# A change to a kernel

A Trainium2 kernel in raw Bass. Each change is traced through the code before it is run; then its result is given, and at the end why.

## The inputs

From the reference program:

~~~python
D_MODEL = 1024
BATCH = 1
SEQ = 512
DEPTH = 2
N_A = DEPTH // 2
N_B = DEPTH - N_A
RET_HEADS = 4
RET_QK_DIM = D_MODEL // RET_HEADS
RET_V_DIM = 2 * RET_QK_DIM
RET_V_TOTAL = RET_HEADS * RET_V_DIM
RET_CHUNK = 128
A_IN_WIDTH = 2 * D_MODEL + 2 * RET_V_TOTAL
SWA_HEAD_DIM = 64
SWA_Q_HEADS = D_MODEL // SWA_HEAD_DIM
SWA_KV_HEADS = SWA_Q_HEADS // 8
SWA_GROUP = SWA_Q_HEADS // SWA_KV_HEADS
SWA_Q_WIDTH = SWA_Q_HEADS * SWA_HEAD_DIM
KV_WIDTH = SWA_KV_HEADS * SWA_HEAD_DIM
WINDOW = 128
BLOCK = 128
REL_BUCKETS = 32
REL_MAX_DIST = 128
EPS = 1e-6
DEPTH_2 = 1
D_MIX = D_MODEL
MLA_HEADS = 4
MLA_NOPE = 128
MLA_ROPE = 64
MLA_QK = MLA_NOPE + MLA_ROPE
MLA_V = 128
MLA_Q_LORA = 384
MLA_KV_LORA = 256
DIFF_HEADS = 4
DIFF_DQK = 64
DIFF_DV = 2 * DIFF_DQK
IN_MLA = MLA_Q_LORA + MLA_KV_LORA + MLA_ROPE
IN_DIFF_Q = DIFF_HEADS * 2 * DIFF_DQK
IN_DIFF_V = DIFF_HEADS * DIFF_DV
IN_COLS = IN_MLA + 2 * IN_DIFF_Q + IN_DIFF_V
ROPE_THETA = 10000.0
Q_BLOCK = 128
RMS_EPS = 1e-6
def setup_inputs(seed=0):
    out = dict(first_inputs(seed))
    for name, value in second_inputs(seed + 1).items():
        if name != "x":
            out[name + "_2"] = value
    return out
def setup_inputs(seed=0):
    import zlib
    import numpy as np
    out = dict(_drawn_inputs(seed))
    spreads = {}
    factors = {'kv_norm_g': 8.0,
     'k_norm_g': 8.0,
     'b_norm_g': 8.0,
     'b_q_norm_g': 8.0,
     'b_sinks': 6.701,
     'ada_b_2': 4.533,
     'norm1_g_2': 8.0,
     'mla_q_lat_g_2': 22.472,
     'mla_w_q_up_2': 5.953,
     'mla_kv_lat_g_2': 24.598,
     'mla_w_kv_up_2': 3.583,
     'mla_q_g_2': 25.12,
     'mla_k_g_2': 8.0,
     'diff_q_g_2': 64.0,
     'diff_k_g_2': 64.0,
     'diff_lq1_2': 64.0,
     'diff_lk1_2': 64.0,
     'diff_lq2_2': 200.0,
     'diff_lk2_2': 8.0,
     'diff_subln_g_2': 200.0,
     'norm2_g_2': 8.0,
     'peer_w_q_2': 3.006,
     'peer_sub_keys_2': 3.026,
     'peer_u_2': 3.343,
     'peer_v_2': 3.0}
    for name, (base, spread) in spreads.items():
        noise = np.random.default_rng([zlib.crc32(name.encode()), seed]).standard_normal(out[name].shape)
        drawn = base * np.exp(spread * noise) if base else spread * noise
        out[name] = __import__('jax').numpy.asarray(drawn.astype(out[name].dtype))
    for name, factor in factors.items():
        out[name] = (out[name] * factor).astype(out[name].dtype)
    return out
~~~

## The kernel

This version passes the check below. Parts that the changes do not touch are left out, as marked.

~~~python
from collections import namedtuple
from contextlib import ExitStack
import numpy as np
import concourse.bass as bass
from concourse import mybir
F32 = mybir.dt.float32
U32 = mybir.dt.uint32
F32R = mybir.dt.float32r
F16 = mybir.dt.float16
ALU = mybir.AluOpType
ACT = mybir.ActivationFunctionType
AX = mybir.AxisListType
P = 128
T = 512
NT = T // P
D = 1024
KD = D // P
# ... lines 18 to 21 left out
SWA_H, SWA_D, SWA_KV = 16, 64, 2
# ... lines 23 to 28 left out
MLA_H, NOPE, ROPE = 4, 128, 64
# ... lines 30 to 43 left out
RSTEPS = STEPS // REGIONS
# ... lines 45 to 47 left out
GATE_SCALE = 2.0 ** 15
# ... lines 49 to 58 left out
HIGHEST = 3.0e38
# ... lines 60 to 68 left out
for _name, _n in (("a_g", KD), ("kv_g", KD), ("b_g", KD), ("n1_g", KD), ("n2_g", KD), ("c", KD),
# ... lines 70 to 81 left out
ADA_IN_A = 8
# ... lines 83 to 109 left out
def plan_jobs():
# ... lines 111 to 114 left out
    for n in range(12):
        for i in range(4):
            jobs.add("a_in", n, i)
        if ADA_LAG <= n < ADA_IN_A + ADA_LAG:
# ... lines 119 to 128 left out
    jobs.add("ada", ADA_IN_A)
    for half in range(2):
        for t in range(NT):
            jobs.add("a_out", half, t)
        for n in (1,) if half == 0 else (2, 3):
            jobs.add("ada", ADA_IN_A + n)
    for k in range(KD):
        jobs.add("xT_b", k)
    for t in range(NT):
        jobs.add("kv", t)
# ... lines 139 to 261 left out
def network(nc, ins, out):
# ... lines 263 to 282 left out
    for n in range(1, 12):
        pieces += mixed(a_in[n], ada_w[n - ADA_LAG]) if ADA_LAG <= n < ADA_IN_A + ADA_LAG else a_in[n]
    for n in range(4):
        pieces += mixed(cut(("a_out", n), ins["a_w_out"][n], BANK, 2, "split", ("a_out", n // 2, NT - 1) if n % 2 else None),
                        ada_w[ADA_IN_A + n])
    pieces += cut(("kv", 0), ins["w_kv"], 256, 4, "plain", ("kv", NT - 1))
# ... lines 289 to 306 left out
    counted = {piece.name: n + 1 for n, piece in enumerate([x for x in splits if x.last is None])}
    with ExitStack() as ctx:
# ... lines 309 to 312 left out
        def sem(name):
            return ctx.enter_context(nc.semaphore(name))
# ... lines 315 to 342 left out
        ps = ctx.enter_context(nc.psum_tensor("ps", [P, NB, BANK], F32))
# ... lines 344 to 357 left out
        def col(name, k=0, n=1):
            at = COLS[name][0] + k
            return cols[:, at:at + n]
# ... lines 361 to 368 left out
        o_hi = {"a_out": parts("o_hi_a", "work", 0, RET_K, T), "b_out": parts("o_hi_b", "work", 12288, KD, T),
                "c_out": parts("o_hi_c", "work", 0, KD, T)}
        o_lo = {"a_out": parts("o_lo_a", "work", 8192, RET_K, T), "b_out": parts("o_lo_b", "work", 16384, KD, T),
# ... lines 372 to 382 left out
        b_kvT, b_qT, b_xn, b_qn = W(0, KD, T), W(0, KD, T), W(16384, NT, D), W(8192, NT, D)
# ... lines 384 to 429 left out
        e_sum = kept[7][:, 0:GATHERED * PEER_H].rearrange("p (h u) -> p h u", u=GATHERED)
        e_inv = kept[7][:, 16:16 + GATHERED * PEER_H].rearrange("p (h u) -> p h u", u=GATHERED)
        r_y = [tables[:, 0:D], hT[:, 0:4, 0:GATHERED * P]]
        LateRanking = namedtuple("LateRanking", "rank eq sums sel")
        def late_places(place):
            def Y(at, *dims):
                n = int(np.prod(dims))
                v = place[:, at:at + n]
                return v.rearrange("p (a b) -> p a b", b=dims[-1]) if len(dims) == 2 else \
                    v.rearrange("p (a b c) -> p a b c", b=dims[1], c=dims[2]) if len(dims) == 3 else v
            n, k = GATHERED, GATHERED * TOPK
            return LateRanking(
                rank=Ranking(
                    scr=Y(0, 2 * n, NKEYS), cand=Y(512, n, SUMS), cscr=Y(784, n, SUMS), eq=None,
                    v=Y(1056, 2, n, TOPK), idxf=Y(1120, 2, n, TOPK), idx=Y(1184, 2, n, TOPK).bitcast(U32),
                    pos=Y(1248, 3, k).bitcast(U32), posf=Y(1344, 2, k), past=Y(1408, k)),
                eq=[Y(0, k, TOPK), Y(512, k, TOPK)], sums=Y(1440, n, TOPK), sel=Y(1472, 2, n, TOPK))
        late = [late_places(W(14336, 2048))] + [late_places(ring[:, 10240:12288])] * (PEER_H - 1)
        d_h2 = tables[:, 2048:4096].rearrange("p (t d) -> p t d", d=D)
        grid = W(0, RSTEPS, RSTEPS, PAIR * BATCH).rearrange("p x y (j t) -> p x y j t", t=BATCH)
        u_ring, v_ring = W(16384, 2, PAIR, KD, P), W(20480, 2, PAIR, D)
        twins = lambda v: v.bitcast(F16).rearrange("p (g n t) -> p g n t", g=BATCH // TWIN, t=TWIN)
        wide_iota = consts[:, 0:NKEYS * TWIN // 2].bitcast(F16).rearrange("p (i t) -> p i t", t=TWIN)
        hot_i = [twins(ring[:, 8192 + b * 1024:8192 + (b + 1) * 1024]) for b in range(2)]
        hot_j = [[twins(v) for v in vs] for vs in ((ysum[:, 0:256], ysum[:, 256:512]), (spare[:, 0:256], spare[:, 256:512]))]
        g_rest = spare[:, 0:DT]
        experts = [W(8192 + r * 2 * D, 2 * D) for r in range(4)] + \
                  [ring[:, r * 2 * D:(r + 1) * 2 * D] for r in (2, 3, 0, 1)]
        quarters = lambda v: v.rearrange("p (a b) -> p a b", b=GATHERED * P)
        row_v = [[v[:, D:2 * D] for v in experts], [quarters(v[:, D:2 * D]) for v in experts]]
        bank_full = [sem(f"bank_full{b}") for b in range(NB)]
        bank_free = [sem(f"bank_free{b}") for b in range(NB)]
        piece_loaded = [sem(f"piece_loaded{s}") for s in range(NPIECE)]
        w_high = sem("w_high")
# ... lines 464 to 469 stand in the diff
        x_loaded = [sem(f"x_loaded{t}") for t in range(NT)]
        const_loaded = sem("const_loaded")
        ret_loaded = sem("ret_loaded")
        row_loaded = sem("row_loaded")
        gate_bias = sem("gate_bias")
        bias_kept = sem("bias_kept")
        bias_loaded = sem("bias_loaded")
        made = sem("made")
        sq_done = sem("sq_done")
        ms_done = sem("ms_done")
        rr_done = sem("rr_done")
        xn_done = sem("xn_done")
        silu_c = sem("silu_c")
        ada_step = sem("ada_step")
        mod_done = sem("mod_done")
        qk_tmp = sem("qk_tmp")
        qk_done = sem("qk_done")
        z_sq = sem("z_sq")
        z_ms = sem("z_ms")
        z_r = sem("z_r")
        bias_done = sem("bias_done")
        k_sq = sem("k_sq")
        k_ss = sem("k_ss")
        k_ms = sem("k_ms")
        k_r = sem("k_r")
        k_n = sem("k_n")
        hn_sq = sem("hn_sq")
        hn_ss = sem("hn_ss")
        hn_ms = sem("hn_ms")
        hn_r = sem("hn_r")
        kvl_scaled = sem("kvl_scaled")
        sw_s = sem("sw_s")
        sw_m = sem("sw_m")
        sw_d = sem("sw_d")
# ... lines 504 to 557 left out
        def full(eng, *key):
            b, use = jobs(*key)
            eng.wait_ge(bank_full[b], use + 1)
            return ps[:, b, :]
# ... lines 562 to 566 left out
        def raw(*name):
            c = place[name]
            n = pieces[c].src.shape[1]
            at = c % NPIECE * PIECE
            return ring[:, at:at + n].rearrange("p (k c) -> p k c", k=pieces[c].kt)
# ... lines 572 to 578 left out
        def used(eng, piece):
            if piece.last is None:
# ... lines 581 to 587 left out
        def _(sp):
# ... lines 589 to 593 left out
            for c, piece in enumerate(pieces):
# ... lines 595 to 611 left out
                if name == ("a_out", 1, 0):
# ... lines 613 to 649 left out
        def _(pe):
            opened = [0]
            def start(*key):
                assert jobs.number[key] == opened[0], key
                opened[0] += 1
                b, use = jobs(*key)
                if use:
                    pe.wait_ge(bank_free[b], use)
                return ps[:, b, :]
            def end(mm, *key):
                mm.then_inc(bank_full[jobs(*key)[0]], 1)
            def transposes(key, src, ready=None):
                o = start(*key)
                for t in range(NT):
                    s = src(t)
                    if ready is not None:
                        ready(t)
                    mm = pe.transpose(o[0:s.shape[1], t * P:(t + 1) * P], s, ident[:])
                end(mm, *key)
            def stream_transposes(name, xn, n):
                def one(k, t):
                    mm = pe.transpose(ps[:, jobs(name, k)[0], t * P:(t + 1) * P], xn[:, t, k * P:(k + 1) * P], ident[:])
                    if t == NT - 1:
                        end(mm, name, k)
# ... lines 674 to 682 left out
            def project(keys_, names, x, tokens, width, tile_major=0, ready=[lambda k: None] * 2, order=range(4),
# ... lines 684 to 708 left out
                for name, ks in steps[:major]:
                    pe.wait_ge(w_split, split_at[name] + 1)
                    for i in range(4):
                        mm = one(i, name, ks)
                        if name == names[-1]:
                            end(mm, *keys_[i])
                    if name in counted:
                        mm.then_inc(w_used, 1)
                for i in order if tile_major else ():
                    ahead(i)
                    for name, ks in steps[major:]:
# ... lines 720 to 722 left out
                        if name == names[-1]:
                            end(mm, *keys_[i])
                        elif i == order[-1]:
                            mm.then_inc(w_used, 1)
            def tokens_by_features(key, lhsT, w, kt, c0, width, t, ready=None):
                o = start(*key)
                for k in range(kt):
                    if ready is not None and t == 0:
                        drained(pe, ready, k)
                    mm = pe.matmul(o[:, 0:width], lhsT[:, k, t * P:(t + 1) * P], w(k)[:, c0:c0 + width],
                                   start=(k == 0), stop=(k == kt - 1))
                end(mm, *key)
# ... lines 735 to 742 left out
            def ada(n):
# ... lines 744 to 753 left out
                end(mm, "ada", n)
# ... lines 755 to 758 left out
            end(pe.matmul(o[0:SWA_H, 0:384], bias_w, bias_hot, start=True, stop=True), "bias", 0)
            pe.wait_ge(made, 1)
            for n in range(12):
                project([("a_in", n, i) for i in range(4)], [("a_in", n, p) for p in range(4)],
                        (x_hi, x_lo["a"], 0), n >= RET_H, BANK,
                        ready=[lambda k: pe.wait_ge(x_high, k + 1), lambda k: drained(pe, "xT_a", k)])
                if ADA_LAG <= n < ADA_IN_A + ADA_LAG:
                    ada(n - ADA_LAG)
            for h in range(RET_H + 1):
                if h < RET_H:
                    pe.wait_ge(qk_done, 4 * (h + 1))
                    for j in range(NT):
                        o = start("ret_s", h, j)
                        for e in range(2):
                            mm = pe.matmul(o[:, 0:T - j * P], a_k[:, h, e, j * P:(j + 1) * P],
                                           a_q[:, h, e, j * P:T], start=(e == 0), stop=(e == 1))
                        end(mm, "ret_s", h, j)
                if h >= 1:
                    g = h - 1
                    for t in range(NT):
                        drained(pe, "a_in", RET_H + g, t)
                    for i in range(NT):
                        drained(pe, "ret_s", g, i)
                        o = start("ret_o", g, i)
                        for j in range(i + 1):
                            mm = pe.matmul(o, a_sT[:, g % 2, j, (i - j) * P:(i - j + 1) * P],
                                           a_v[:, j, g * BANK:(g + 1) * BANK], start=(j == 0), stop=(j == i))
                        end(mm, "ret_o", g, i)
            for f in range(RET_K):
                transposes(("zT_a", f), lambda t: a_z[:, t, f * P:(f + 1) * P],
                           lambda t: drained(pe, "ret_o", f // 4, t))
            ada(ADA_IN_A)
            output("a_out", "zT_a", 2, 0, ((ADA_IN_A + 1,), (ADA_IN_A + 2, ADA_IN_A + 3)))
            stream_transposes("xT_b", b_xn, 1)
# ... lines 793 to 799 stand in the diff
            def swa_scores(v, i):
                n, g = v // SWA_KV, v % SWA_KV
                k0, w0 = max(n - 1, 0) * P, P if n == 0 else 0
                if n == 0:
                    drained(pe, "kT", g)
                    for half in range(2):
                        drained(pe, "qT", SWA_JOBS * g + i + half)
                os = [start("swa_s", v, i + half) for half in range(2)]
                for m in range(2):
                    for half in range(2):
                        rows_ = slice(half * SWA_D, (half + 1) * SWA_D)
                        mm = pe.matmul(os[half][:, m * SWA_W + w0:(m + 1) * SWA_W],
                                       b_qT[rows_, SWA_JOBS * g + i + m, n * P:(n + 1) * P],
                                       b_kT[rows_, g, k0:(n + 1) * P], start=True, stop=True)
                        if m == 1:
                            end(mm, "swa_s", v, i + half)
            def swa_turned(v, i):
                o = start("swa_pT", v, i)
                pe.wait_ge(sw_pn, v + 1)
                for m in range(2):
                    for kt in range(1 if v < SWA_KV else 0, 2):
                        c = (2 * m + kt) * P
                        mm = pe.transpose(o[:, c:c + P], b_s[v % 4][:, 2 * i + m, kt * P:(kt + 1) * P], ident[:])
                end(mm, "swa_pT", v, i)
            def swa_output(q):
                for half in range(2):
                    o = start("swa_o", q, half)
                    for g in range(SWA_KV):
                        for i in range(2 * half, 2 * half + 2):
                            drained(pe, "swa_pT", SWA_KV * q + g, i)
                    for kt in range(1 if q == 0 else 0, 2):
                        for g in range(SWA_KV):
                            pT = b_pT[(SWA_KV * q + g) % SWA_BUFFERS]
                            mm = pe.matmul(o[g * SWA_D:(g + 1) * SWA_D, :],
# ... lines 834 to 836 left out
                    end(mm, "swa_o", q, half)
# ... lines 838 to 884 left out
            q_w = lambda k: raw("q_up", 0, k)[:, 0, :]
            kv_w = lambda k: raw("kv_up", 0, k)[:, 0, :]
            for t in range(NT):
                tokens_by_features(("q_nope", t), c_qlT, q_w, 3, 0, 512, t)
                tokens_by_features(("q_rope", t), c_qlT, q_w, 3, 512, 256, t)
# ... lines 890 to 895 left out
            for n in range(n_units + ATT_LAG):
                if n < n_units:
                    kind, h, i = att_units[n]
                    q, N = slice(i * P, (i + 1) * P), (i + 1) * P
                    if kind == "m":
# ... lines 901 to 907 left out
                        end(mm, "att_s", n, 0)
                    else:
# ... lines 910 to 912 left out
                        for c in range(2):
                            rows_ = slice(c * ROPE, (c + 1) * ROPE)
                            mm = pe.matmul(os[c][:, 0:N], c_qdT[rows_, h, q], c_kdT[rows_, h, 0:N], start=True, stop=True)
                            end(mm, "att_s", n, c)
# ... lines 917 to 921 left out
                if n < NT:
                    tokens_by_features(("k_nope", n), c_kvlT, kv_w, 2, 0, 512, n)
                    tokens_by_features(("v_up", n), c_kvlT, kv_w, 2, 512, 512, n)
# ... lines 925 to 933 left out
                if ATT_PT <= n < n_units + ATT_PT:
# ... lines 935 to 944 left out
                    end(mm, "att_pT", m)
                if n >= ATT_LAG:
# ... lines 947 to 957 left out
                    end(mm, "att_o", m)
# ... lines 959 to 964 left out
            def part_transposes(name, tiles, ready):
                for j in range(KD // 2):
# ... lines 967 to 972 left out
                    end(mm, name, j)
# ... lines 974 to 977 left out
            def query(name, piece, f, tokens, ks):
                w = raw(piece, f, 0)
# ... lines 980 to 987 left out
                if ks[-1] == KD - 1:
                    end(mm, name, f)
            def key_scores(queries, name, g, buf):
# ... lines 991 to 995 left out
                end(mm, name, g)
# ... lines 997 to 1005 left out
            for i in range(GATHERED * 2):
# ... lines 1007 to 1012 left out
                end(mm, "h2", i)
# ... lines 1014 to 1017 left out
            def table(i, src):
# ... lines 1019 to 1022 left out
                end(mm, "pairs", i)
# ... lines 1024 to 1076 left out
                if m < U_FIRST:
                    query("pqL", "pql", f, LATE, ALL[half * 4:half * 4 + 4])
                    if half == 1:
                        key_scores("pqL", "peer_l", f - 1, f - 1)
                elif m < U_FIRST + 4 * PAIR:
                    if m == U_FIRST:
                        key_scores("pqL", "peer_l", f - 1, f - 1)
                    n, j = divmod((m - U_FIRST) // 2, PAIR)
                    dense_u(n, 16, range(j, j + 1), ALL[half * 4:half * 4 + 4])
            for b in range(4):
                pe.wait_ge(bank_free[b], jobs.uses[b])
            for n in range(2):
                dense_v(n, n, 16, first=n == 0)
                dense_u(n, 32, range(0, 1))
                spread_gates(n + RSTEPS, n)
                dense_u(n, 32, range(1, PAIR))
            for q in range(REGIONS):
                with pe.Fori(q == 0, RSTEPS // 2 - (q == REGIONS - 1)) as turn:
                    for s in range(2):
                        n = turn * 2 + (q * RSTEPS + s)
                        dense_v(n, s, (turn + q * RSTEPS // 2) * 16 + 16)
                        dense_u(s, (turn + q * RSTEPS // 2) * 16 + 32, range(0, 1))
                        if q + 1 < REGIONS:
                            spread_gates(n + RSTEPS, s)
                        dense_u(s, (turn + q * RSTEPS // 2) * 16 + 32, range(1, PAIR))
            dense_v(STEPS - 2, STEPS % 2, STEPS // 2 * 16)
            last_dense_v(STEPS - 1, 1 - STEPS % 2, STEPS // 2 * 16)
        @block.vector
        def _(dve):
            def stream_norm(n, xn, t, turn=None):
                dve.wait_ge(rr_done, NT * n + (t if turn is None else turn) + 1)
                dve.tensor_scalar(xn[:, t, :], xres[:, t, :], stat[:, 2, t:t + 1], None, ALU.mult).then_inc(xn_done, 1)
            def gate_columns():
                dve.wait_ge(gate_bias, 16)
# ... lines 1111 to 1117 stand in the diff
                    for t in range(NT):
                        if half == 1 and t >= 2:
                            stream_norm(n, xn, t - 2)
                        if name == "a_out" and half == 0 and t == 0:
                            dve.wait_ge(x_again, 16 * NT)
                        o = full(dve, name, half, t)
                        x = xres[:, t, half * BANK:(half + 1) * BANK]
                        if gate is None:
                            taken(dve.tensor_tensor(x, x, o, ALU.add), name, half, t)
                        else:
                            i = half * NT + t
                            dve.tensor_tensor(tmp[:, i % 2, :], o, gate[:, half * BANK:(half + 1) * BANK],
                                              ALU.mult).then_inc(out_tmp, 1)
# ... lines 1131 to 1136 stand in the diff
                if n >= 2:
                    full(dve, "ada", n - 2)
                for k in range(KD):
                    if k % 2 == 0:
                        arrived(dve, "ada", n, k // 2)
                    w = raw("ada", n, k // 2)[:, k % 2, :]
                    if k == 0:
                        dve.tensor_scalar(y[:], w, csil[:, k:k + 1], None, ALU.mult).then_inc(ada_step, 1)
                    else:
                        dve.wait_ge(ada_step, KD * n + k)
                        dve.scalar_tensor_tensor(y[:], w, csil[:, k:k + 1], y[:],
                                                 ALU.mult, ALU.add).then_inc(ada_step, 1)
            def ada_out(n):
                part, half = ADA_ORDER[n] // 2, ADA_ORDER[n] % 2
                o = full(dve, "ada", n)
                if part in (2, 5):
                    g = gates[:, part // 3, half * BANK:(half + 1) * BANK]
                    taken(dve.tensor_tensor(g, o, g, ALU.add), "ada", n)
                else:
                    taken(dve.tensor_tensor(modcol[:, part, half * 4:half * 4 + 4], o[:, 0:4],
                                            col("ada_b", part * KD + half * 4, 4), ALU.add), "ada", n)
            for t in range(NT):
                stream_norm(0, a_xn, t)
            dve.wait_ge(const_loaded, 32)
            for k in range(KD):
                o = full(dve, "xT_a", k)
                dve.wait_ge(x_high, k + 1)
                taken(dve.scalar_tensor_tensor(x_lo["a"][:, k, :], o, col("a_g", k), x_hi[:, k, :], ALU.mult,
                                               ALU.subtract), "xT_a", k)
            o = full(dve, "bias", 0)
            dve.wait_ge(row_loaded, 16 * 7)
            dve.tensor_tensor(bias_mask, o[0:SWA_H, 0:384], bias_mask, ALU.add).then_inc(bias_done, 1)
            dve.wait_ge(bias_done, 1)
            taken(dve.tensor_scalar(bias_mask, bias_mask, float(SWA_D ** 0.5), None, ALU.mult), "bias", 0)
            dve.wait_ge(silu_c, 1)
            dve.wait_ge(ret_loaded, 32)
            for n in range(12):
# ... lines 1174 to 1184 left out
                        taken(dve.tensor_tensor(dst[:, n, 1, :], o, cos, ALU.mult), "a_in", n, 2 * i + 1)
                        taken(dve.tensor_tensor(tmp[:, 1, :], e, sin, ALU.mult), "a_in", n, 2 * i)
                        dve.wait_ge(qk_tmp, 2 * (u + 1))
                        dve.tensor_tensor(dst[:, n, 0, :], dst[:, n, 0, :], tmp[:, 0, :],
                                          ALU.subtract).then_inc(qk_done, 1)
                        drained(dve, "a_in", n, 2 * i + 1)
                        drained(dve, "a_in", n, 2 * i)
                        dve.tensor_tensor(dst[:, n, 1, :], dst[:, n, 1, :], tmp[:, 1, :],
                                          ALU.add).then_inc(qk_done, 1)
                if 1 <= n <= ADA_IN_A:
                    ada(n - 1)
                if ADA_LAG <= n < ADA_IN_A + ADA_LAG:
                    ada_out(n - ADA_LAG)
            ada(ADA_IN_A)
            for h in range(RET_H + 1):
                if h < RET_H:
                    for j in range(NT):
                        o = full(dve, "ret_s", h, j)
                        if h >= 2:
                            full(dve, "ret_o", h - 2, NT - 1)
                        taken(dve.tensor_tensor(a_sT[:, h % 2, j, 0:T - j * P], o[:, 0:T - j * P],
                                                decay[:, h, 0:T - j * P], ALU.mult), "ret_s", h, j)
                if h >= 1:
                    for i in range(NT):
                        u = (h - 1) * NT + i
                        dve.wait_ge(z_r, u + 1)
                        drained(dve, "a_in", 8 + h - 1, i)
                        o = full(dve, "ret_o", h - 1, i)
                        z = a_z[:, i, (h - 1) * BANK:h * BANK]
                        taken(dve.scalar_tensor_tensor(z, o, rstat[:, 2, u:u + 1], z, ALU.mult, ALU.mult),
                              "ret_o", h - 1, i)
            for f in range(RET_K):
                o = full(dve, "zT_a", f)
                dve.wait_ge(o_high, f + 1)
# ... lines 1219 to 1234 stand in the diff
            ksq = tmp[:, 0, :].rearrange("p (t g d) -> p t g d", g=SWA_KV, d=SWA_D)
            dve.tensor_tensor(ksq, kview, kview, ALU.mult).then_inc(k_sq, 1)
            dve.wait_ge(k_sq, 1)
            kss = astat[:, 0, 0:8].rearrange("p (t g) -> p t g", g=SWA_KV)
            dve.tensor_reduce(kss, ksq, AX.X, ALU.add).then_inc(k_ss, 1)
            dve.wait_ge(k_r, 1)
            kr = astat[:, 2, 0:8].rearrange("p (t g) -> p t g", g=SWA_KV)
            for dup in range(2):
                dve.tensor_tensor(b_kn[:, :, :, dup, :], kview,
                                  kr.unsqueeze(3).to_broadcast([P, NT, SWA_KV, SWA_D]), ALU.mult).then_inc(k_n, 1)
            def hn_reduce(n):
                key, what, at, heads, width = hn_units[n]
                b = n % 4
                sq = sqbuf(n)[:, 0:heads * width].rearrange("p (h d) -> p h d", d=width)
                dve.wait_ge(hn_sq, n + 1)
                if n >= 4:
                    dve.wait_ge(hn_r, n - 3)
                dve.tensor_reduce(hstat[:, b, 0, 0:heads], sq, AX.X, ALU.add).then_inc(hn_ss, 1)
            def hn_scale(n, dst):
                key, what, at, heads, width = hn_units[n]
                dve.wait_ge(hn_r, n + 1)
                o = full(dve, *key)
                r = hstat[:, n % 4, 2, 0:heads].unsqueeze(2).to_broadcast([P, heads, width])
                scaled = dve.tensor_tensor(dst.rearrange("p (h d) -> p h d", d=width),
                                           o[:, at:at + heads * width].rearrange("p (h d) -> p h d", d=width),
                                           r, ALU.mult)
                if what == "kvl":
                    scaled.then_inc(kvl_scaled, 1)
                else:
                    taken(scaled, *key)
            def hn_run(n0, n1, dst, after=None):
                for n in range(n0, n1 + 2):
                    if n < n1:
                        hn_reduce(n)
                    if n >= n0 + 2:
                        hn_scale(n - 2, dst(n - 2))
                        if after is not None:
# ... lines 1272 to 1276 left out
            for g in range(SWA_KV):
                o = full(dve, "kT", g)
                taken(dve.tensor_scalar(b_kT[:, g, :], o, col("k_g"), None, ALU.mult), "kT", g)
            for i in range(0, KD, 2):
                o = full(dve, "qT", i)
                taken(dve.tensor_scalar(b_qT[:, i, :], o, col("q_g"), None, ALU.mult), "qT", i)
            dve.tensor_scalar(n_sinks, row("sinks"), -1.0, None, ALU.mult).then_inc(sinks_done, 1)
            for i, (part, g) in enumerate(((1, "n1_g"), (4, "n2_g"))):
                for c in range(2):
                    drained(dve, "ada", (2 if i == 0 else 6) + c)
                dve.scalar_tensor_tensor(modcol[:, part, :], modcol[:, part, :], 1.0, col(g, 0, KD),
# ... lines 1288 to 1290 left out
            def swa_reduce(v, i):
# ... lines 1292 to 1298 left out
                for m in range(2):
                    h = 2 * i + m
                    mm = dve.tensor_tensor_reduce(
                        out=s[:, h, w0:SWA_W], in0=o[:, m * SWA_W + w0:(m + 1) * SWA_W],
                        in1=b_bias[:, 2 * SWA_JOBS * g + h, w0:SWA_W], scale=-float(SWA_D ** -0.5), scalar=HIGHEST,
# ... lines 1304 to 1367 left out
            add_residual("b_out", 2, c_xn)
# ... lines 1369 to 1379 left out
            for i in range(2):
                dve.tensor_tensor_reduce(out=ysum[:, i * ROPE:(i + 1) * ROPE], in0=row(f"lq{i + 1}"),
                                         in1=row(f"lk{i + 1}"), scale=1.0, scalar=0.0, op0=ALU.mult,
# ... lines 1383 to 1387 left out
            dve.tensor_scalar(lam[:, 6:7], col("sub_g"), 1.0 - LAMBDA_INIT, None, ALU.mult).then_inc(sub_done, 1)
# ... lines 1389 to 1443 left out
            def att_scores(n):
# ... lines 1445 to 1447 left out
                for c in range(1 if kind == "m" else 2):
# ... lines 1449 to 1455 left out
                    taken(dve.tensor_tensor_reduce(
                        out=c_s[:, sl, 0:N], in0=o[:, 0:N], in1=mask,
                        scale=-float((NOPE + ROPE) ** -0.5 if kind == "m" else ROPE ** -0.5), scalar=HIGHEST,
# ... lines 1459 to 1526 left out
            for n in range(4):
                drained(dve, "ada", ADA_IN_A + n)
# ... lines 1529 to 1755 left out
            def dot_rows(n, pair):
                h, k = n // HEAD_STEPS, n % HEAD_STEPS * STEP_K + pair
                for u in range(GATHERED):
# ... lines 1759 to 1761 left out
                    dve.tensor_tensor_reduce(out=experts[e][:, 0:D], in0=experts[e][:, 0:D], in1=d_h2[:, u, :],
                                             scale=1.0, scalar=0.0, op0=ALU.mult, op1=ALU.add,
# ... lines 1764 to 1783 left out
            def gathered_out(u, ready):
                dve.wait_ge(g_used, ready)
                y, gate = xres[:, u, :], gates[:, 1, :]
                if u == 1:
                    y, gate = quarters(y), quarters(gate)
                dve.tensor_tensor(y, r_y[u], gate, ALU.mult).then_inc(out_ready, 1)
# ... lines 1790 to 1793 left out
            def gating(n):
# ... lines 1795 to 1799 left out
                gate = grid[:, n % RSTEPS] if region % 2 == 0 else grid[:, :, n % RSTEPS]
                dve.tensor_tensor(gated, gated, gate.rearrange("p b j t -> p j b t"), ALU.mult).then_inc(dense_coef, 1)
# ... lines 1802 to 1844 left out
        def _(act):
# ... lines 1846 to 1853 left out
            def high_parts(end):
                while split_n[0] < min(end, len(splits)):
# ... lines 1856 to 1862 left out
                    act.activation(w_hi[q % NPIECE][:, 0:n], ring[:, at:at + n], ACT.Copy).then_inc(w_high, 1)
# ... lines 1864 to 1866 left out
            def stream_squares(n, xn, ready, tiles=range(NT)):
                for t in tiles:
                    ready(t)
                    act.activation(xn[:, t, :], xres[:, t, :], ACT.Square,
# ... lines 1871 to 1873 left out
            high_parts(NPIECE)
            for k in range(KD):
                o = full(act, "xT_a", k)
                act.activation(x_hi[:, k, :], o, ACT.Copy, scale=col("a_g", k)).then_inc(x_high, 1)
            act.activation(csil[:], col("c", 0, KD), ACT.Silu).then_inc(silu_c, 1)
            drained(act, "bias", 0)
            act.dma_start(ins["bias_rows"].rearrange("p h u -> h p u"),
                          bias_mask.unsqueeze(1).to_broadcast([SWA_H, P, 384])).then_inc(bias_kept, 16)
            for n in range(12):
                high_parts_for("a_in", n, 3)
                for t in range(NT) if n >= RET_H else ():
                    o = full(act, "a_in", n, t)
                    if n < 2 * RET_H:
                        taken(act.activation(a_v[:, t, (n - 4) * BANK:(n - 3) * BANK], o, ACT.Copy), "a_in", n, t)
                    else:
                        taken(act.activation(a_z[:, t, (n - 8) * BANK:(n - 7) * BANK], o, ACT.Silu), "a_in", n, t)
            high_parts(split_at["a_out", 0, 0] + NPIECE)
            for h in range(RET_H):
                for i in range(NT):
                    u = h * NT + i
                    o = full(act, "ret_o", h, i)
                    if u >= 2:
                        act.wait_ge(z_sq, u - 1)
                    elif u == 0:
                        act.wait_ge(qk_done, 16)
                    act.activation(tmp[:, u % 2, :], o, ACT.Square, accum_out=rstat[:, 0, u:u + 1]).then_inc(z_sq, 1)
            for f in range(RET_K):
                o = full(act, "zT_a", f)
                act.activation(o_hi["a_out"][:, f, :], o, ACT.Copy).then_inc(o_high, 1)
            high_parts(split_at["b_in", 0, 0] + 2)
            def from_out(name):
                def ready(t):
                    drained(act, name, 0, t)
# ... lines 1907 to 1917 stand in the diff
                drained(act, "zT_a", f)
            act.dma_start(b_bias, bass.AP(ins["bias_rows"].tensor, P - 1, [[SWA_H * 384 - 1, P], [384, SWA_H], [1, SWA_W]]))\
               .then_inc(bias_loaded, 16)
            for t in range(NT):
                o = full(act, "kv", t)
                taken(act.activation(b_kv[:, t, :], o[:, 0:256], ACT.Copy), "kv", t)
            def hn_square(n):
                key, what, at, heads, width = hn_units[n]
                o = full(act, *key)
                if what == "kpe":
                    act.wait_ge(kvl_scaled, key[2] + 1)
                if n >= 2:
                    act.wait_ge(hn_ss, n - 1)
                act.activation(sqbuf(n)[:, 0:heads * width], o[:, at:at + heads * width], ACT.Square).then_inc(hn_sq, 1)
            act.wait_ge(k_ss, 1)
            for n in range(2):
                high_parts_for("b_in", n, 3)
                for t in range(NT):
                    hn_square(n * NT + t)
            def swa_kept(v, i):
                c0 = P if v < SWA_KV else 0
                o = full(act, "swa_pT", v, i)
                if v >= SWA_BUFFERS:
                    full(act, "swa_o", (v - SWA_BUFFERS) // 2, 1)
                dst = b_pT[v % SWA_BUFFERS][:, 2 * i:2 * i + 2, :]
                src = o.rearrange("p (m c) -> p m c", m=2)
                taken(act.activation(dst[:, :, c0:SWA_W], src[:, :, c0:SWA_W], ACT.Copy), "swa_pT", v, i)
            def swa_exps(v):
                m_, d_, l_, es_ = (swa_stat(a, v) for a in range(4))
                w0 = P if v < SWA_KV else 0
                act.wait_ge(sw_m, v + 1)
                if v >= 4:
                    act.wait_ge(sw_pn, v - 3)
                for h in range(2 * SWA_JOBS):
                    s = b_s[v % 4][:, h, w0:SWA_W]
                    act.activation(s, s, ACT.Exp, scale=-1.0, bias=m_[:, h:h + 1],
# ... lines 1954 to 1959 left out
            def gated_high(q):
                for half in range(2):
                    act.wait_ge(sw_u, 2 * q + half + 1)
                    at = slice(4 * half, 4 * half + 4), slice(q * P, (q + 1) * P)
                    act.activation(o_hi["b_out"][:, at[0], at[1]], b_z[:, at[0], at[1]], ACT.Copy).then_inc(o_high, 1)
            high_parts(split_at["b_in", 3, 3])
            for t in range(NT):
                gate_silu(2, t)
                o = full(act, "qT", 2 * t + 1)
                taken(act.activation(b_qT[:, 2 * t + 1, :], o, ACT.Copy, scale=col("q_g")), "qT", 2 * t + 1)
# ... lines 1970 to 1990 left out
            for k in range(KD):
                o = full(act, "xT_c", k)
                act.activation(x_hi[:, k, :], o, ACT.Identity, scale=modcol[:, 1, k:k + 1],
# ... lines 1994 to 1997 left out
            for n, chunk in enumerate((0, 1, None, 2, 3)):
                if chunk is not None:
                    high_parts(c_ahead[chunk])
                for t in range(NT):
                    if chunk == 2 and t == 2:
                        for i in range(3):
                            o = full(act, "qlT", i)
                            taken(act.activation(c_qlT[:, i, :], o, ACT.Copy, scale=col("qlat_g", i)), "qlT", i)
                        for i in range(2):
                            o = full(act, "kvlT", i)
                            taken(act.activation(c_kvlT[:, i, :], o, ACT.Copy, scale=col("kvlat_g", i)), "kvlT", i)
                    hn_square(HN_SWA + n * NT + t)
            high_parts(split_at["c_out", 0, 0])
            for t in range(NT):
                o = full(act, "c_in", 4, t)
                taken(act.activation(c_dv[:, t, :], o, ACT.Copy), "c_in", 4, t)
            for n in range(HN_PROJ, HN_PROJ + 8):
                hn_square(n)
            for h in range(DIFF_H):
                o = full(act, "qdT", h)
                taken(act.activation(c_qdT[:, h, :], o, ACT.Copy), "qdT", h)
                o = full(act, "kdT", h)
                taken(act.activation(c_kdT[:, h, :], o, ACT.Copy), "kdT", h)
# ... lines 2021 to 2023 left out
            act.activation(c_kpeT[0], o, ACT.Copy, scale=own_rows[:, 0:1])
            taken(act.activation(c_kpeT[1], o, ACT.Copy, scale=own_rows[:, 1:2]), "kpeT", 0)
            n_units = len(att_units)
            for n in range(n_units + ATT_LAG):
                if n < n_units:
                    kind, h, i = att_units[n]
                    N = (i + 1) * P
                    for c in range(1 if kind == "m" else 2):
# ... lines 2032 to 2036 left out
                        act.activation(s, s, ACT.Exp, scale=-1.0, bias=astat[:, c, at],
                                       accum_out=astat[:, 4 + c, at]).then_inc(at_p, 1)
                if n < NT:
                    hn_square(HN_PROJ + 8 + n)
                    o = full(act, "v_up", n)
                    taken(act.activation(c_v[:, n, :], o, ACT.Copy), "v_up", n)
                for what, h in TURNED.get(n, ()):
                    o = full(act, what, h)
                    if what == "qnT":
                        taken(act.activation(c_qnT[:, h, :], o, ACT.Copy, scale=col("mq_g")), "qnT", h)
                    elif what == "knT":
                        taken(act.activation(c_knT[:, h, :], o, ACT.Copy, scale=col("mk_g")), "knT", h)
                    else:
                        taken(act.activation(c_qrT[h], o, ACT.Copy), "qrT", h)
                if n >= ATT_FIRST and n % 3 == 0:
                    high_parts(split_at["c_out", 0, 0] + min((n - ATT_FIRST) // 3 + 1, NPIECE))
                if ATT_PT <= n < n_units + ATT_PT:
# ... lines 2054 to 2059 left out
                    taken(act.activation(c_pT[:, m % 8, 0:N], o[:, 0:N], ACT.Copy), "att_pT", m)
                if n >= ATT_LAG:
                    kind, h, i = att_units[n - ATT_LAG]
                    if kind == "d":
# ... lines 2064 to 2068 left out
                        act.activation(c_sq[u % 2], c_od[i][:, h * P:(h + 1) * P], ACT.Square, scale=SQ_SCALE,
                                       accum_out=rstat[:, 0, at:at + 1]).then_inc(od_sq, 1)
            act.wait_ge(sub_done, 1)
            for k in range(KD):
                o = full(act, "mT", k)
                if k < 4:
                    act.activation(o_hi["c_out"][:, k, :], o, ACT.Copy).then_inc(o_high, 1)
                else:
                    act.activation(o_hi["c_out"][:, k, :], o, ACT.Copy, scale=lam[:, 6:7]).then_inc(o_high, 1)
            high_parts(len(splits))
            def modulate(name, j, at):
                o = full(act, name, j)
                for k in (2 * j, 2 * j + 1):
                    mm = act.activation(hT[:, k, at:at + 2 * P], o[:, k % 2 * 2 * P:(k % 2 + 1) * 2 * P], ACT.Identity,
                                        scale=modcol[:, 4, k:k + 1], bias=modcol[:, 3, k:k + 1])
# ... lines 2084 to 2094 left out
            def keep_query(name, scores, f):
# ... lines 2096 to 2098 left out
                taken(act.activation(d_qT[:, f % 4, :], o[:, 0:DT], ACT.Copy), name, f)
            def keep_late(g):
                o = full(act, "peer_l", g)
                taken(act.activation(late_s[:, g, :, :].rearrange("p t n -> p (t n)"), o[:, 0:DT], ACT.Copy), "peer_l", g)
            for f in range(2 * PEER_H + 1):
# ... lines 2104 to 2108 left out
                if f >= 1:
                    o = full(act, "peer_s", f - 1)
                    taken(act.activation(d_s[f - 1][:].rearrange("p t n -> p (t n)"), o[:, 0:DT], ACT.Copy),
                          "peer_s", f - 1)
            act.activation(wide_iota, iota[:].unsqueeze(2).to_broadcast([P, NKEYS, TWIN]), ACT.Copy)\
               .then_inc(iota_ready, 1)
            for i in range(GATHERED * 2):
                o = full(act, "h2", i)
                taken(act.activation(d_h2[:, i // 2, (i % 2) * BANK:(i % 2 + 1) * BANK], o, ACT.Copy), "h2", i)
# ... lines 2118 to 2125 left out
            def keep_gates(region, m):
# ... lines 2127 to 2129 left out
                act.activation(dst, ps[:, 6 + s, :].rearrange("p (t n j) -> p n j t", n=RSTEPS, j=PAIR), ACT.Copy,
                               scale=1.0 / GATE_SCALE).then_inc(spread_kept, 1)
# ... lines 2132 to 2170 left out
        def _(pool):
# ... lines 2172 to 2200 left out
            def low_parts(end):
                while split_n[0] < min(end, len(splits)):
# ... lines 2203 to 2211 left out
            low_parts(split_at["a_out", 0, 0] + NPIECE)
# ... lines 2213 to 2234 left out
            for n, chunk in enumerate((0, 1, None, 2, 3)):
                if chunk is not None:
# ... lines 2237 to 2306 left out
def shape_constants():
# ... lines 2308 to 2318 left out
    col = np.arange(896)[None, :] - 384
    c["causal"] = np.where(col <= np.arange(P)[:, None], 0.0, NEG).astype(f)
# ... lines 2321 to 2331 left out
def lay_out(i):
# ... lines 2333 to 2345 left out
    gate = wb[:, D:].reshape(D, SWA_H, SWA_D)[:, pairs, :].reshape(D, D)
    a["b_w_in"] = _chunks(np.concatenate([q, gate], 1), BANK)
# ... lines 2348 to 2367 left out
    col = {"a_g": i["a_norm_g"], "kv_g": i["kv_norm_g"], "b_g": i["b_norm_g"], "n1_g": i["norm1_g_2"],
# ... lines 2369 to 2371 left out
    a["cols"] = np.ascontiguousarray(np.concatenate([_colvec(np.asarray(col[n])) for n in COLS], 1))
# ... lines 2373 to 2395 left out
~~~

## The check

Each version is built for the chip and then run in the instruction-level simulator with its race detector on. The run must end, and the outputs must be finite and agree with the reference within bounds. A version can fail by a data race, a semaphore race, a deadlock, NaN or inf, wrong values, a read of memory that it has not written, or a refusal by the build. The simulator fills memory that was never written with NaN and refuses most reads of bytes that still belong to an earlier tile.

## Change 1, to the kernel above

~~~diff
--- before.py
+++ after.py
@@ -464,6 +464,8 @@
         w_split = sem("w_split")
         w_used = sem("w_used")
         x_high = sem("x_high")
+        kvT_even = sem("kvT_even")
+        kvT_odd = sem("kvT_odd")
         o_high = sem("o_high")
         x_low = sem("x_low")
         x_again = sem("x_again")
@@ -793,7 +795,13 @@
             for p in range(2):
                 arrived(pe, "kv", 0, p)
             for t in range(NT):
-                tokens_by_features(("kv", t), b_kvT, lambda k: raw("kv", 0, k // 4)[:, k % 4, :], KD, 0, 256, t, "xT_b")
+                o = start("kv", t)
+                for k in range(KD):
+                    if t == 0:
+                        pe.wait_ge((kvT_even, kvT_odd)[k % 2], k // 2 + 1)
+                    mm = pe.matmul(o[:, 0:256], b_kvT[:, k, t * P:(t + 1) * P], raw("kv", 0, k // 4)[:, k % 4, :],
+                                   start=(k == 0), stop=(k == KD - 1))
+                end(mm, "kv", t)
             def swa_input(n):
                 project([("b_in", n, t) for t in range(NT)], [("b_in", n, p) for p in range(4)],
                         (x_hi, x_lo["b"], 0), n < 2, BANK, ready=[lambda k: drained(pe, "xT_b", k)] * 2)
@@ -1111,7 +1119,7 @@
                 ada_out(ADA_IN_A)
                 ada_out(ADA_IN_A + 1)
                 ada(ADA_IN_A + 3)
-            def add_residual(name, n, xn, gate=None, between=None):
+            def add_residual(name, n, xn, gate=None, between=None, ahead_of_last=None):
                 for half in range(2):
                     if half == 1 and between is not None:
                         between()
@@ -1131,6 +1139,8 @@
                             dve.wait_ge(out_tmp, i + 1)
                             taken(dve.tensor_tensor(x, x, tmp[:, i % 2, :], ALU.add), name, half, t)
                 for t in range(NT - 2, NT):
+                    if t == NT - 1 and ahead_of_last is not None:
+                        ahead_of_last()
                     stream_norm(n, xn, t)
             def ada(n):
                 y = ada_sum[n % 2]
@@ -1219,16 +1229,25 @@
                 taken(dve.tensor_tensor(o_lo["a_out"][:, f, :], o, o_hi["a_out"][:, f, :], ALU.subtract), "zT_a", f)
             ada(ADA_IN_A + 1)
             ada(ADA_IN_A + 2)
-            add_residual("a_out", 1, b_xn, between=gate_columns)
-            for n in range(2, 4):
-                ada_out(ADA_IN_A + n)
-            for k in range(KD):
+            def last_gates():
+                for n in range(2, 4):
+                    ada_out(ADA_IN_A + n)
+            add_residual("a_out", 1, b_xn, between=gate_columns, ahead_of_last=last_gates)
+            def kv_even(k):
+                o = full(dve, "xT_b", k)
+                dve.tensor_scalar(b_kvT[:, k, :], o, col("kv_g", k), None, ALU.mult).then_inc(kvT_even, 1)
+            def b_low(k):
                 o = full(dve, "xT_b", k)
                 dve.wait_ge(x_high, KD + k + 1)
-                if k % 2 == 0:
-                    dve.tensor_scalar(b_kvT[:, k, :], o, col("kv_g", k), None, ALU.mult)
                 taken(dve.scalar_tensor_tensor(x_lo["b"][:, k, :], o, col("b_g", k), x_hi[:, k, :], ALU.mult,
                                                ALU.subtract), "xT_b", k)
+            kv_even(0)
+            kv_even(2)
+            b_low(0)
+            kv_even(4)
+            kv_even(6)
+            for k in range(1, KD):
+                b_low(k)
             for t in range(NT):
                 drained(dve, "kv", t)
             kview = b_kv[:, :, 0:P].rearrange("p t (g d) -> p t g d", d=SWA_D)
@@ -1907,11 +1926,20 @@
                     drained(act, name, 1, t)
                 return ready
             stream_squares(1, b_xn, from_out("a_out"))
-            for k in range(KD):
+            def kv_odd(k):
                 o = full(act, "xT_b", k)
-                if k % 2:
-                    act.activation(b_kvT[:, k, :], o, ACT.Copy, scale=col("kv_g", k))
+                act.activation(b_kvT[:, k, :], o, ACT.Copy, scale=col("kv_g", k)).then_inc(kvT_odd, 1)
+            def b_high(k):
+                o = full(act, "xT_b", k)
+                if k % 2 == 0:
+                    act.wait_ge(kvT_even, k // 2 + 1)
                 act.activation(x_hi[:, k, :], o, ACT.Copy, scale=col("b_g", k)).then_inc(x_high, 1)
+            kv_odd(1)
+            b_high(0)
+            for k in range(3, KD, 2):
+                kv_odd(k)
+            for k in range(1, KD):
+                b_high(k)
             high_parts(split_at["b_in", 0, 0] + NPIECE)
             act.wait_ge(bias_kept, 16)
             for f in range(RET_K):
~~~

### Trace

1. Hunks in order.
- Semaphores: `kvT_even` and `kvT_odd` are added.
- PE: the `kv` projection is written inline. The wait `drained(pe, "xT_b", k)` becomes a wait on `kvT_even` or `kvT_odd`. Operands stay `b_kvT`, the ring and the `kv` banks.
- DVE `add_residual`: a hook `ahead_of_last` runs before the last `stream_norm`.
- DVE: `ada_out(ADA_IN_A + 2)` and `+ 3` move into that hook. The `xT_b` loop is split into `kv_even` (writes `b_kvT`) and `b_low` (writes `x_lo["b"]`).
- ACT: the `xT_b` loop is split into `kv_odd` (writes `b_kvT`) and `b_high` (writes `x_hi`), with a new wait on `kvT_even`.

2. Semaphore counts. DVE calls `kv_even` for 0, 2, 4, 6, so `kvT_even` reads 1, 2, 3, 4. PE waits `k // 2 + 1`: k=0 asks 1, k=4 asks 3, k=6 asks 4. ACT calls `kv_odd(1)`, then `range(3, KD, 2)`, which is 3, 5, 7. `kvT_odd` reads 1 to 4, and PE asks 1 for k=1 and 4 for k=7. Each semaphore has one incrementing engine and nothing clears it, so no wait can be met by a different increment.

3. `x_high`. The `xT_a` loop gives 8. `b_high(0)` and then `range(1, KD)` keep the order 0..7, so `b_high(k)` brings the count to `KD + k + 1`. `b_low(k)` waits for exactly that. Reordering the `kv_odd` writes does not disturb the count.

4. Does PE read `b_kvT` before it is written? For t=0 each matmul k sits behind the semaphore attached to the instruction that writes `b_kvT[:, k, :]` over its whole width of 512. For t=1..3 the PE has already passed all eight waits. The increments ride on the producing instructions, which the Trainium skill's PSUM page asks for as the completion signal. RAW is covered.

5. Does writing `b_kvT` earlier hit a live tile? `b_kvT` is `W(0, KD, T)`, over `o_hi["a_out"]`, which starts at work 0 with 16 × 512 elements. Its PE readers are the `a_out` matmuls, issued before `stream_transposes("xT_b", b_xn, 1)`. `kv_even` and `kv_odd` both begin with `full(..., "xT_b", k)`. The tensor-engine page of the Trainium skill states that matmuls complete in program order, so a full `xT_b` bank means the `a_out` reads are over. The DVE read for `o_lo` is earlier on DVE, and PE's reads of `o_lo` come after it.
DVE formerly waited on `x_high` before this write. What that wait ordered was ACT's earlier work: the `o_hi` writes, already awaited by `dve.wait_ge(o_high, f + 1)` up to f=15; the squares into `b_xn` at 16384; and the weight parts in `w_hi`. None of these leaves an ACT access at work 0 to 4096 unordered.

6. PSUM bank conflicts. Reads by DVE and ACT in one bank collide too, so every bank needs an order.
- Bank of `xT_b` 0: `kv_even(0)` on DVE, then `b_high(0)` on ACT behind `kvT_even` ≥ 1, then `b_low(0)` on DVE behind `x_high` ≥ 9.
- Bank of 4: `kv_even(4)`, then `b_high(4)` behind `kvT_even` ≥ 3, then `b_low(4)` behind `x_high` ≥ 13.
- Bank of 1: `kv_odd(1)` and `b_high(1)` are both on ACT, then `b_low(1)` behind `x_high` ≥ 10.
- Bank of 7: `kv_odd(7)`, `b_high(7)`, then `b_low(7)` behind 16.
The ACT queue is strict FIFO, so in the odd banks `b_high(k)` is behind `kv_odd(k)`. No pair of engines shares a bank unordered.

7. Reuse of the banks by PE. `start("kv", t)` waits `bank_free[b] >= use`; only `taken` in `b_low` frees an `xT_b` bank, and that follows all other readers in step 6. The removed `drained` also kept PE from reading `x_hi` and `x_lo["b"]` too early. The next reader is `swa_input`, whose printed `ready=[lambda k: drained(pe, "xT_b", k)] * 2` carries its own wait. Nothing was left uncovered there.

8. Can the three engines block one another? The bank map in the jobs class is left out; suppose `kv` 0 takes the bank of any `xT_b` job.
- DVE: `kv_even(0)`, `kv_even(2)` need only transposes. `b_low(0)` needs `b_high(0)`.
- ACT: `kv_odd(1)` needs a transpose; `b_high(0)` needs `kvT_even` 1, already issued ahead of DVE's own wait. Then `kv_odd(3)`, `(5)`, `(7)` need transposes only.
- DVE: `kv_even(4)`, `kv_even(6)` follow. After them `kvT_even` is 4, so `b_high(2)`, `(4)`, `(6)` all pass.
- `b_low(1)` to `b_low(7)` follow `b_high` in the same order.
None of these waits for a `kv` job, and the transposes are issued before `kv` on PE. The chain ends for any bank map.

9. The moved `ada_out`. `ada_out(ADA_IN_A + 2)` waits `full(dve, "ada", n)` before `stream_norm(1, b_xn, 3)`. Could PE need that last norm first? The plan adds `a_out` half 1, then `ada` +2 and +3, then `xT_b`; `start` asserts that order, so PE issues both `ada` jobs before the transposes that need tile 3. Their DVE sums exist: `ada(ADA_IN_A + 2)` precedes `add_residual`, and `ada(ADA_IN_A + 3)` runs in `gate_columns` at the start of half 1. The lines inside PE's `ada` are left out, but the DVE work they can depend on is ahead of the hook in the queue.
The move goes the safe way for banks too: `ada` banks are freed earlier, before any `xT_b` job that reuses one.

10. Values of the moved `ada_out`. It updates `gates` or `modcol` in place from the bank; `gate_bias` has been awaited in `gate_columns`, called from `between`, which runs at half 1 and so before the hook. `stream_norm` touches `xres`, `stat` and `b_xn`, which `ada_out` does not. The other printed `add_residual` call, for `"b_out"`, takes the default `None`.

11. Python scope and legality. `last_gates` calls `ada_out`, defined higher up in the same function. The PE loop uses `start`, `raw`, `end` with the same slices as `tokens_by_features` with c0=0, width 256. `tensor_scalar` with a column scalar and `ACT.Copy` with a column scale are the instructions the old loop already held, with only increments added. The piece `kv` is released by `("kv", NT - 1)`, still ended by the same job.

12. Semaphore budget. Two more are taken from the 256 of the core. The sum cannot be formed, since lines are left out; the printed names suggest somewhat over a hundred.

13. Weighing. No fault was met. The riskiest new access is `kv_even` reading even `xT_b` banks on DVE without the former `x_high` wait, beside ACT's `b_high` on the same bank. The line `act.wait_ge(kvT_even, k // 2 + 1)` closes it, and `b_low`'s `x_high` wait closes the return. The forecast is that the version passes, with the left-out job map and semaphore total as the remaining doubt.

Verdict before the run: it passes the check (chance of passing: 91 in 100).

### Result

The version passed the check. It also gave the right result on a Trainium2 chip.

## Why change 1 passed

A near version failed with a data race:

~~~text
PsumBankConflict: PSUM bank conflict (core 0): Activation READ(ps) and the earlier DVE READ(ps) both use PSUM bank 5, partitions 0-31, and nothing orders them: the earlier instruction is DVE instruction #231 and engine Activation is only synchronized with DVE instructions through #230.
[cut]
~~~

From that version to this one:

~~~diff
--- before.py
+++ after.py
@@ -1243,7 +1243,8 @@
                                                ALU.subtract), "xT_b", k)
             kv_even(0)
+            kv_even(2)
             b_low(0)
-            for k in range(2, KD, 2):
-                kv_even(k)
+            kv_even(4)
+            kv_even(6)
             for k in range(1, KD):
                 b_low(k)
@@ -1926,10 +1927,18 @@
                 return ready
             stream_squares(1, b_xn, from_out("a_out"))
-            for k in range(KD):
+            def kv_odd(k):
                 o = full(act, "xT_b", k)
+                act.activation(b_kvT[:, k, :], o, ACT.Copy, scale=col("kv_g", k)).then_inc(kvT_odd, 1)
+            def b_high(k):
+                o = full(act, "xT_b", k)
+                if k % 2 == 0:
+                    act.wait_ge(kvT_even, k // 2 + 1)
                 act.activation(x_hi[:, k, :], o, ACT.Copy, scale=col("b_g", k)).then_inc(x_high, 1)
-                for odd in range(1, KD, 2) if k == 0 else ():
-                    o = full(act, "xT_b", odd)
-                    act.activation(b_kvT[:, odd, :], o, ACT.Copy, scale=col("kv_g", odd)).then_inc(kvT_odd, 1)
+            kv_odd(1)
+            b_high(0)
+            for k in range(3, KD, 2):
+                kv_odd(k)
+            for k in range(1, KD):
+                b_high(k)
             high_parts(split_at["b_in", 0, 0] + NPIECE)
             act.wait_ge(bias_kept, 16)
~~~

The easiest place to break is two engines reading one PSUM bank. In the original kernel DVE executed `dve.wait_ge(x_high, KD + k + 1)` before its even `b_kvT` copy, so ACT had finished with the bank by then. Here `kv_even(k)` reads after `full(dve, "xT_b", k)` alone, and ACT reads the same bank in `b_high(k)`. The line that keeps this right is `act.wait_ge(kvT_even, k // 2 + 1)`. `b_low`'s `x_high` wait then orders the second DVE read after ACT. In odd banks `kv_odd` and `b_high` are both on ACT, and `b_low` follows `x_high`.

The near version had no `kvT_even` wait on ACT. Its message names exactly this: an Activation READ and an earlier DVE READ of bank 5, with ACT synchronized to DVE only through #230, while the read is #231. Likely that pair is `kv_even(0)` and `b_high(0)`; the message does not name the lines and the bank map is left out.

The rule, no unordered accesses by two engines to one bank and quadrant, comes from the message. The Trainium skill's PSUM page agrees: ScalarE-read with VectorE-read on one bank and quadrant raises `PSUM_COLLISION`. The near version on a chip: not run.

The trace in hindsight. The forecast was right. Step 6 decided it: it paired the reads bank by bank and closed the even ones with the `kvT_even` wait and the return with `x_high` (recounted: 9, 13, 10, 16 for k = 0, 4, 1, 7, correct). Step 13 named that same wait as the deciding line.

A false phrase, harmless: step 10 says `ada_out` "updates `gates` or `modcol` in place". Only the `gates` branch does; the `modcol` branch writes the bank plus `col("ada_b", ...)`.

Step 8's conclusion "for any bank map" is too wide. If `xT_b` jobs 1 and 7 shared a bank, `kv_odd(7)` would wait for a transpose that waits for `b_low(1)`, and `b_low(1)` needs `b_high(1)`, which stands behind `kv_odd(7)` on ACT. The order needs the `xT_b` jobs to sit in banks that do not make such a cycle.

Step 8 did not have the bank map, step 9 relied on the left-out lines of PE's `ada`, and step 12 guessed the semaphore total. The pass settles that the build accepted the two semaphores and that the printed order does not deadlock.

To carry over. When a change moves one engine's read of a PSUM bank ahead of the wait that placed it after another engine's read, check that a new wait orders the pair the other way, even though both only read.
